# A change to a kernel

A Trainium2 kernel in raw Bass. Each change is traced through the code before it is run; then its result is given, and at the end why.

## The inputs

From the reference program:

~~~python
D_MODEL = 1024
BATCH = 1
SEQ = 256
DEPTH = 1
GRID_W = 64
CTX_LEN = 256
HEAD_DIM = 64
GLA_WIDTH = D_MODEL // 4
RWKV_WIDTH = D_MODEL // 4
SSD_WIDTH = D_MODEL - GLA_WIDTH - RWKV_WIDTH
GLA_HEADS = GLA_WIDTH // HEAD_DIM
GLA_DV = HEAD_DIM
GLA_DK = HEAD_DIM // 2
GLA_KEY_WIDTH = GLA_HEADS * GLA_DK
GLA_GATE_RANK = 16
GLA_GATE_TAU = 16.0
GLA_CHUNK = 16
RWKV_HEADS = RWKV_WIDTH // HEAD_DIM
RWKV_N = HEAD_DIM
RWKV_DECAY_RANK = 32
RWKV_A_RANK = 32
RWKV_GATE_RANK = 64
RWKV_DECAY_SCALE = 0.606531
RWKV_LN_EPS = 64e-5
SSD_HEADS = SSD_WIDTH // HEAD_DIM
SSD_P = HEAD_DIM
SSD_N = 128
SSD_GROUPS = 2
SSD_CONV = 4
SSD_CHUNK = 64
N_EXPERTS = 32
TOP_K = 4
D_FF = D_MODEL
SWIGLU_LIMIT = 7.0
SWIGLU_ALPHA = 1.702
NORM_EPS = 1e-6
GLA_COLS = 2 * GLA_KEY_WIDTH + 2 * GLA_WIDTH + 2 * GLA_GATE_RANK
RWKV_COLS = 3 * RWKV_WIDTH + 2 * RWKV_DECAY_RANK + RWKV_A_RANK + RWKV_GATE_RANK
SSD_XBC = SSD_WIDTH + 2 * SSD_GROUPS * SSD_N
IN_COLS = GLA_COLS + RWKV_COLS + SSD_COLS
~~~

The reference program's inputs, by name, type and shape:

~~~text
x: float32 [1, 256, 1024]
c: float32 [1, 1024]
ctx: float32 [1, 256, 1024]
c_ctx: float32 [1024]
w_ada: float32 [1, 1024, 6144]
b_ada: float32 [1, 6144]
norm1_g: float32 [1, 1024]
norm2_g: float32 [1, 1024]
w_in: float32 [1, 1024, 3280]
gla_gate_w: float32 [1, 2, 16, 128]
gla_gate_b: float32 [1, 2, 128]
gla_norm_g: float32 [1, 4, 64]
rw_mu: float32 [1, 2, 928]
rw_w0: float32 [1, 2, 256]
rw_w2: float32 [1, 2, 32, 256]
rw_a0: float32 [1, 256]
rw_a2: float32 [1, 32, 256]
rw_g2: float32 [1, 64, 256]
rw_kk: float32 [1, 256]
rw_ka: float32 [1, 256]
rw_rk: float32 [1, 4, 64]
rw_lnx_g: float32 [1, 4, 64]
rw_lnx_b: float32 [1, 4, 64]
ssd_conv_w: float32 [1, 4, 1024]
ssd_conv_b: float32 [1, 1024]
ssd_dt_bias: float32 [1, 2, 8]
ssd_a_log: float32 [1, 2, 8]
ssd_d: float32 [1, 8]
ssd_norm_g: float32 [1, 512]
w_out: float32 [1, 1024, 1024]
router_w: float32 [1, 1024, 32]
router_b: float32 [1, 32]
moe_w_gu: float32 [1, 32, 1024, 2048]
moe_b_gu: float32 [1, 32, 2048]
moe_w_down: float32 [1, 32, 1024, 1024]
moe_b_down: float32 [1, 32, 1024]
final_norm_g: float32 [1024]
~~~

## The kernel

This version passes the check below. Parts that the changes do not touch are left out, as marked.

~~~python
from contextlib import ExitStack
import concourse.bass as bass
import numpy as np
from concourse import mybir
from concourse.alu_op_type import AluOpType as ALU
F32 = mybir.dt.float32
I32 = mybir.dt.int32
ACT = mybir.ActivationFunctionType
P = 128
D, L, NT = 1024, 256, 512
KD = D // P
GRID_W = 64
DECAY = 0.606531
# ... lines 14 to 68 left out
        g, _, before, _ = self.at[name]
# ... lines 70 to 73 left out
    def arrived(self, eng, name):
        g, value, _, _ = self.at[name]
        eng.wait_ge(self.full[g], value)
    def drained(self, name, ins):
        ins.then_inc(self.free[self.at[name][0]], 1)
    def partly(self, eng, name, parts):
        g, _, before, _ = self.at[name]
        eng.wait_ge(self.free[g], before + parts)
    def emptied(self, eng, name):
        g, _, _, after = self.at[name]
# ... lines 84 to 86 left out
PROJ = {
# ... lines 88 to 100 left out
    "rv": (tile(RW0 + 512), tile(RW0 + 640)),
}
W_GROUPS = [("ll", "gq"), ("gv", "og"), ("B", "C"), ("xs0", "xs1"), ("z0", "z1"), ("rk", "rr"), ("sg", "rv")]
# ... lines 104 to 123 left out
def round_table():
# ... lines 125 to 132 left out
    t += [("st", 1, 1), ("rv", 0, 1), ("rz0", 1, 1), ("rz1", 1, 1), ("ra", 1, 1), ("rkn", 0, 1), ("rg", 1, 1), ("rvt", 0, 1)]
# ... lines 134 to 140 left out
def rwkv_round_table():
# ... lines 142 to 146 left out
    def prepare(s, part):
        if part == 0:
            both(f"cu{s}", upper)
# ... lines 150 to 192 left out
def hybrid_block(nc, a):
    with ExitStack() as ctx:
# ... lines 195 to 260 left out
        Sst = sb_.take(2, 512)
# ... lines 262 to 287 left out
        lw = rp.take(4, 512)
# ... lines 289 to 291 left out
        QG = [level_masks.take(4, 2, 64) for _ in range(2)]
# ... lines 293 to 304 left out
        eb = [over(x, 768).take(3, 2, P) for x in (w0b, csil)]
# ... lines 306 to 314 left out
        bon_tmp = eb[0].rearrange("p a b c -> p (a b c)")[:, 0:512]
# ... lines 316 to 329 left out
        xpos = ma.take(4)
        after = lambda first, n: Area(first.offset, first.offset + n)
        masks = Area(C_TXB * P, C_IOTA * P)
        m5h, glu, lin, sgm = (masks.take(512) for _ in range(4))
        biases = after(w0b, 768)
        act_, selw = biases.take(512), biases.take(2, 2, SLOTS)
        factors = after(W2A, 1024)
        ye, actT = factors.take(512), factors.take(4, 2, SLOTS)
        rows = after(csil, 768)
        SW, sel = rows.take(2, L), rows.take(2, 2 * SLOTS)
        gT = after(rtw, 256).take(L)
        small_masks = after(C[:, C_SMALL, :], 256)
        rt1, rt2 = small_masks.take(2, E), small_masks.take(2, E)
        left = small_masks.take(2, E + 4)
        BD = slice(64, 64 + E)
        r2 = sgm[:, 0:L]
        partial = glu[:, 0:L]
        msk3 = act_[:, 0:192].rearrange("p (a b) -> p a b", a=2)
        sq2 = h2k.rearrange("p a b -> p (a b)")
        ring_start = first_blocks + [slots[0], slots[2], slots[4]] + [xT.rearrange("p k t -> p (k t)"), h2T.rearrange("p k t -> p (k t)")]
        ring = [arena[:, ap.offset:ap.offset + 4096] for ap in ring_start] + held
        result = ring[0][:, 0:2 * D].rearrange("p (a b) -> p a b", a=2)
        full = [sem(f"pair_full{g}") for g in range(5)]
        free = [sem(f"pair_free{g}") for g in range(5)]
        R = Rounds(round_table(), full, free)
        bank_full = [sem(f"bank_full{g}") for g in range(8)]
        bank_free = [sem(f"bank_free{g}") for g in range(8)]
        Q = Rounds(rwkv_round_table(), bank_full, bank_free)
        named = lambda names: [sem(n) for n in names.split()]
        ident_in = sem("ident_in")
        consts_in, params_in, x_in, mats_in, xT_in = named("consts_in params_in x_in mats_in xT_in")
        late_in = sem("late_in")
        zeroed = sem("zeroed")
        slot_full = {s: sem(f"slot_full{s}") for s in (0, 1, 2, 3, 4, 5, 12, 13)}
        ring_full = [sem(f"ring_full{r}") for r in range(RING + 2)]
        ring_free = [sem(f"ring_free{r}") for r in range(RING + 2)]
        slot_free = {s: sem(f"slot_free{s}") for s in (0, 1, 2, 3, 4, 5, 12, 13)}
        vec_step, act_step, moe_vec = named("vec_step act_step moe_vec")
        pool_step, kk_norm = named("pool_step kk_norm")
        silu_c, squares1, var1, root_ready, diag_ready, mod_ready = named("silu_c squares1 var1 root_ready diag_ready mod_ready")
        conv_init, conv_silu = named("conv_init conv_silu")
        dt_abs, dt_exp, dt_ready, ctx_w, xw_ready = named("dt_abs dt_exp dt_ready ctx_w xw_ready")
# ... lines 372 to 379 stand in the diff
        rt_max, rt_exp, mask_ready, gates_ready, onehot_ready = named("rt_max rt_exp mask_ready gates_ready onehot_ready")
        sel_ready, selw_ready, gathered, hg_ready, glu_ready, sig_ready, act_ready = named(
            "sel_ready selw_ready gathered hg_ready glu_ready sig_ready act_ready")
        ye_ready, selT_done, sw_ready, scattered, bias_gated = named("ye_ready selT_done sw_ready scattered bias_gated")
        actT_done, actT_ready, te_ready, extra_pos = named("actT_done actT_ready te_ready extra_pos")
        f_sq, f_var, fg_ready, out_ready, out_done = named("f_sq f_var fg_ready out_ready out_done")
        def pair(name, n=1024):
            g = R.group(name)
            if g == 4:
                return PS[:, 7, 0:min(n, 512)]
            return PS[:, 2 * g:2 * g + 2, :].rearrange("p a b -> p (a b)")[:, 0:n]
        def bank_of(name):
            return PS[:, 2 * R.group(name) + 1, :]
        def o_of(h):
            return h % 2 * 2 + h // 2
        def bank(name, n=512):
            return PS[:, Q.group(name), 0:n]
        def kept(j):
            return slice(PLAIN, SERIES + 1) if j < DOUBLINGS - 2 else slice(PLAIN, SERIES + 1, 2) if j == DOUBLINGS - 2 else slice(SERIES, SERIES + 1)
        def doubled(name, u, j):
            return PS[:, Q.group(name) + u, 0:384].rearrange("p (m x t) -> p m x t", m=2, x=3)[:, :, kept(j), :]
        def banks(name, n):
            b = Q.group(name)
            return PS[:, b:b + 2, 0:n].rearrange("p b (c y) -> p b c y", c=2)
        def small_mask(i, *shape):
            m = C[:, C_SMALL:C_SMALL + 3, :].rearrange("p a b -> p (a b)")[:, 64 * i:64 * i + 64]
            for _ in shape:
                m = m.unsqueeze(1)
            return m.to_broadcast([P, *shape, 64])
        def tile_of(s, d):
            return TILE_ORDER[d][s]
        def tile_cols(s, d):
            return slice(tile_of(s, d) * P, tile_of(s, d) * P + P)
        def lat_cols(s, d):
            return slice((tile_of(s, d) - 2) * P, (tile_of(s, d) - 1) * P)
        def state(d, i):
            return Nv[d][:, d, :, :] if i == 1 else Sh[d][:, i - 2, :, :]
        def chunk_of(i, d):
            return i % 2 if d == 0 else 1 - i % 2
        def Cb(i, n=1):
            return C[:, i:i + n, :].rearrange("p a b -> p (a b)")
        loads = [(s, 2, "ada", 2 * m) for m, s in enumerate((0, 2, 4, 12))]
# ... lines 422 to 437 left out
        place, before = {}, {}
# ... lines 439 to 559 left out
        def _(pool):
# ... lines 561 to 590 left out
            pool.tensor_tensor(ba, ba, kk, ALU.mult).then_inc(rw_pre, 1)
# ... lines 592 to 594 left out
            pool.tensor_tensor(bon, bon, kT[:, :, L:NT], ALU.mult).then_inc(rw_pre, 1)
# ... lines 596 to 631 left out
        def _(act):
            steps = [0]
            def step(ins):
                ins.then_inc(act_step, 1)
                steps[0] += 1
            def settle():
                act.wait_ge(act_step, steps[0])
            def inverse_root(dst, src):
                step(act.activation(dst, src, ACT.Ln))
                settle()
                return act.activation(dst, dst, ACT.Exp, scale=-0.5)
# ... lines 643 to 654 left out
            for i in range(4):
                R.arrived(act, f"h{i}")
                k = 2 * i
                step(act.activation(hT[:, k, 0:L], pair(f"h{i}")[:, 0:L], ACT.Identity,
                                    bias=mod[:, k, 1:2], scale=A1[:, k, 1:2]))
                ins = act.activation(hT[:, k, L:NT], pair(f"h{i}")[:, L:NT], ACT.Identity,
                                     bias=mod[:, k, 0:1], scale=A1[:, k, 0:1])
# ... lines 662 to 665 left out
            def conv_start(name):
                dst, tile, n = conv[name]
                R.arrived(act, name)
                for j in range(2):
                    act.activation(dst[:, j, :], pair(name)[:, 512 * j:512 * j + n], ACT.Identity,
                                   bias=pc[:, 88 + 60 + tile + j:88 + 61 + tile + j],
                                   scale=pc[:, 88 + 28 + 16 + tile + j:88 + 29 + 16 + tile + j]).then_inc(conv_init, 1)
# ... lines 673 to 677 left out
            step(act.activation(dtmp[:, 1, :], dtmp[:, 0, :], ACT.Exp))
            act.wait_ge(mats_in, 16)
            act.activation(ea, alog, ACT.Exp).then_inc(dt_exp, 1)
# ... lines 681 to 683 left out
            act.activation(lowT[0:64, :], lowT[0:64, :], ACT.Tanh).then_inc(rw_tanh, 1)
            R.arrived(act, "gq")
            step(act.activation(KQ[:, 1, :], pair("gq")[:, 0:L], ACT.Copy, scale=float(32 ** -0.5)))
# ... lines 687 to 689 left out
            act.activation(gzt, gzt, ACT.Exp).then_inc(gz_exp, 1)
# ... lines 691 to 697 left out
            R.drained("gs", act.activation(gE.rearrange("p a b -> p (a b)"), pair("gs", 512), ACT.Exp))
# ... lines 699 to 706 left out
            act.activation(qI, gcum, ACT.Exp).then_inc(qi_exp, 1)
            def level_exp(i):
                act.wait_ge(lv_arg, i + 1)
                act.activation(lv[:, i % 2, :], lv[:, i % 2, :], ACT.Exp).then_inc(lv_exp, 1)
            def gate_silu(q):
                R.arrived(act, f"z{q}")
                R.drained(f"z{q}", act.activation(sz[:, 2 * q:2 * q + 2, :],
                                                  pair(f"z{q}").rearrange("p (a b) -> p a b", a=2)[:, :, 0:L], ACT.Silu))
            level_exp(0)
            level_exp(1)
            conv_start("B")
            level_exp(2)
            conv_start("C")
            level_exp(3)
            conv_end("B")
            conv_end("C")
            conv_start("xs0")
            level_exp(4)
            level_exp(5)
            conv_start("xs1")
            level_exp(6)
            level_exp(7)
            gate_silu(0)
            conv_end("xs0")
            conv_end("xs1")
            gate_silu(1)
            R.arrived(act, "Bt")
            R.drained("Bt", act.copy(Btok[:, :, :].rearrange("p a b -> p (a b)"), pair("Bt", 512)))
            R.arrived(act, "cc")
            act.activation(wct.rearrange("p a b -> p (a b)"), pair("cc")[:, 0:32], ACT.Exp).then_inc(ctx_w, 1)
            R.arrived(act, "xst0")
            R.drained("xst0", act.copy(xtk[:, 0:2, :].rearrange("p a b -> p (a b)"), pair("xst0")))
            R.arrived(act, "xst1")
            R.drained("xst1", act.copy(xtk[:, 2:4, :].rearrange("p a b -> p (a b)"), pair("xst1")))
            R.emptied(act, "gn")
            inverse_root(gsq, gsq).then_inc(gn_std, 1)
            act.wait_ge(gla_done, 1)
            for q in range(4):
                R.arrived(act, f"dc{q}")
                if q:
                    act.wait_ge(w_ready, 2 * q)
                for hh in range(2):
                    R.drained(f"dc{q}", act.activation(EI[:, hh, :], pair(f"dc{q}")[:, 512 * hh:512 * hh + 512], ACT.Exp))
                R.partly(act, f"dc{q}", 3)
                act.activation(eD[:, 0, :], eD[:, 0, :], ACT.Exp).then_inc(E_ready, 1)
                R.emptied(act, f"dc{q}")
                act.activation(eD[:, 1, :], eD[:, 1, :], ACT.Exp).then_inc(E_ready, 1)
                if q == 2:
# ... lines 755 to 761 stand in the diff
                                             bias=pc[:, 88 + 16 + c:88 + 17 + c])
                        if c == 0:
                            step(ins)
                    R.drained("ra", ins)
            R.emptied(act, "rkn")
            inverse_root(kk, kk).then_inc(kk_norm, 1)
            R.arrived(act, "rg")
            R.drained("rg", act.copy(rgt.rearrange("p a b -> p (a b)"), pair("rg", 512)))
            R.arrived(act, "rvt")
            R.drained("rvt", act.copy(Vt.rearrange("p a b -> p (a b)"), pair("rvt")))
            def decays(s, d):
                name = f"cu{s}{d}"
                Q.arrived(act, name)
# ... lines 775 to 783 stand in the diff
                    Q.arrived(act, name)
                    Q.drained(name, act.copy(bt[d][:, s % 2].rearrange("p x k -> p (x k)"), bank(name)))
                for d in range(2):
                    name = f"at{s}{d}"
                    Q.arrived(act, name)
                    Q.drained(name, act.copy(Z[d][:, s % 2, :, 1, :].rearrange("t (p c) k -> t c p k", p=2),
                                             bank(name, 256).rearrange("t (c p k) -> t c p k", c=2, p=2)))
            def values_out(s):
                for d in range(2):
                    name = f"bv{s}{d}"
                    Q.arrived(act, name)
                    Q.drained(name, act.copy(Z[d][:, s % 2, :, 0, :], bank(name, 256).rearrange("t (o v) -> t o v", o=4)))
            def solved_out(s):
                for d in range(2):
                    name = f"qg{s}{d}"
                    Q.arrived(act, name)
                    Q.drained(name, act.copy(QG[d].rearrange("t o x k -> t (o x k)"), bank(name)))
            def updates_out(s):
                for d in range(2):
                    name = f"nv{s}{d}"
                    Q.arrived(act, name)
                    if s:
                        Q.emptied(act, f"rs{2 * s - 1}{d}")
                    Q.drained(name, act.copy(Nv[d], banks(name, 128)))
            def doubled_out(s, j, d):
                name = f"D{j}{s}{d}"
                Q.arrived(act, name)
                Q.drained(name, act.copy(XT[d][:, s % 2, 1, :, kept(j), :], doubled(name, 1, j)))
            for d in range(2):
                decays(0, d)
            R.emptied(act, "sn")
            s2 = ssq.rearrange("p a b -> p (a b)")
            inverse_root(s2[:, 512:1024], s2[:, 0:512]).then_inc(sn_std, 1)
            tokens_out(0)
            for s in range(4):
                for j in range(DOUBLINGS):
                    doubled_out(s, j, 0)
                    if s < 3 and j == 0:
                        decays(s + 1, 0)
                    if s and j == 1:
                        solved_out(s - 1)
                    if s and j == 2:
                        updates_out(s - 1)
# ... lines 827 to 854 left out
            act.activation(rt1, rt1, ACT.Exp).then_inc(rt_exp, 1)
# ... lines 856 to 859 left out
            act.activation(small[:, 44:45], Cb(C_ONE)[:, 0:1], ACT.Sigmoid)
# ... lines 861 to 863 left out
            def sigmoid_half(n, half):
                act.wait_ge(glu_ready, n * 2 + (half + 1))
                act.activation(sgm[:, 256 * half:256 * half + 256], glu[:, 256 * half:256 * half + 256], ACT.Sigmoid, scale=ALPHA).then_inc(sig_ready, 1)
# ... lines 867 to 926 left out
        def _(dve):
            steps = [0]
            def step(ins):
                ins.then_inc(vec_step, 1)
                steps[0] += 1
# ... lines 932 to 1072 left out
            level_out(dve, 7)
            R.arrived(dve, "sc")
            sc = pair("sc").rearrange("p (g s t) -> p g s t", g=2, s=2)
            for g in range(2):
                step(dve.tensor_tensor(scF[:, g, 0, :], sc[:, g, 0, 0:P], Cb(C_TI), ALU.mult))
                step(dve.tensor_copy(scF[:, g, 1, :], sc[:, g, 0, P:L]))
                step(dve.tensor_tensor(scF[:, g, 2, :], sc[:, g, 1, P:L], Cb(C_TI), ALU.mult))
                step(dve.tensor_tensor(scB[:, g, 0, :], sc[:, g, 0, 0:P], Cb(C_TIB), ALU.mult))
                step(dve.tensor_copy(scB[:, g, 1, :], sc[:, g, 1, 0:P]))
                ins = dve.tensor_tensor(scB[:, g, 2, :], sc[:, g, 1, P:L], Cb(C_TIB), ALU.mult)
                if g == 0:
                    step(ins)
            R.drained("sc", ins)
            modulation_row(2)
            level_out(dve, 8)
            R.arrived(dve, "cc")
            dve.wait_ge(ctx_w, 1)
            R.drained("cc", dve.tensor_copy(cumc.rearrange("p a b -> p (a b)"), pair("cc", 64)))
            run(dve.tensor_tensor(wct, wct, dtk[:, 0:2, :], ALU.mult))
            R.arrived(dve, "go")
            R.drained("go", dve.tensor_copy(gO.rearrange("p a b -> p (a b)"), pair("go", 512)))
            R.emptied(dve, "go")
            dve.tensor_tensor(gsq, gO, gO, ALU.mult).then_inc(gsq_ready, 1)
            modulation(2)
            step(dve.scalar_tensor_tensor(out=A2, in0=mod[:, 32:40, 0], scalar=1.0, in1=pc[:, 72:80], op0=ALU.add, op1=ALU.mult))
            shift("rk", 2, (kT[:, 0, :], P, NT), (kT[:, 1, :], P, NT))
            R.arrived(dve, "gn")
            R.drained("gn", dve.tensor_scalar(gsq.rearrange("p a b -> p (a b)"), pair("gn", 512), 1.0 / 64, EPS, ALU.mult, ALU.add))
            R.emptied(dve, "xst0")
            R.emptied(dve, "xst1")
            for tt in range(2):
                for d in range(2):
                    ins = dve.tensor_tensor(xw[:, tt, d, :].rearrange("p (h c) -> p h c", h=8),
                                            xtk[:, tt, :].rearrange("p (h c) -> p h c", h=8),
                                            wct[:, tt, 8 * d:8 * d + 8].unsqueeze(2).to_broadcast([P, 8, 64]), ALU.mult)
                    ins.then_inc(xw_ready, 1)
            dve.wait_ge(gn_std, 1)
            for q in range(2):
                step(dve.scalar_tensor_tensor(out=gO[:, q, :], in0=gO[:, q, :], scalar=B(72 + q), in1=gsq[:, q, :], op0=ALU.mult, op1=ALU.mult))
            settle()
            R.emptied(dve, "og")
            dve.tensor_tensor(cat[:, 0:2, :], gO, gog, ALU.mult).then_inc(gla_done, 1)
# ... lines 1115 to 1122 stand in the diff
                for i, (lo, hi, src, col) in enumerate(((0, 256, dc[:, 0:256], cumc[:, 2, h:h + 1]),
                                                        (256, 384, dc[:, 128:256], cumc[:, 3, h:h + 1]),
                                                        (384, 512, dc[:, 256:384], cumc[:, 2, 8 + h:9 + h]),
                                                        (512, 768, dc[:, 256:512], cumc[:, 3, 8 + h:9 + h]))):
                    ins = dve.tensor_scalar(e[:, lo:hi], src, col, 0.0, ALU.subtract, ALU.min)
                    if i < 3:
                        step(ins)
                R.drained(f"dc{h // 2}", ins)
            def weights(h):
                g = h // 4
                e, w = eD[:, h % 2, :], WD[:, h % 2, :]
                dve.wait_ge(E_ready, h + 1)
                step(dve.tensor_tensor(CI[:, h % 2, :].rearrange("p (a b) -> p a b", a=2),
                                       EI[:, h % 2, :].rearrange("p (a b) -> p a b", a=2),
                                       CT[:, g:g + 1, :].to_broadcast([P, 2, L]), ALU.mult))
                sf, sbk = scF[:, g].rearrange("p a b -> p (a b)"), scB[:, g].rearrange("p a b -> p (a b)")
                for i, (lo, hi, src, col) in enumerate(((0, 256, sf[:, 0:256], dtk[:, 2, h:h + 1]),
                                                        (256, 384, sf[:, 256:384], dtk[:, 3, h:h + 1]),
                                                        (384, 512, sbk[:, 0:128], dtk[:, 2, 8 + h:9 + h]),
                                                        (512, 768, sbk[:, 128:384], dtk[:, 3, 8 + h:9 + h]))):
                    ins = dve.scalar_tensor_tensor(out=w[:, lo:hi], in0=e[:, lo:hi], scalar=col, in1=src, op0=ALU.mult, op1=ALU.mult)
                    if i < 3:
                        step(ins)
                ins.then_inc(w_ready, 1)
            def gather_heads(q):
# ... lines 1148 to 1160 stand in the diff
                if q < 2:
                    R.arrived(dve, f"rz{q}")
                    ins = dve.tensor_tensor(lw[:, 2 * q:2 * q + 2, :], pair(f"rz{q}").rearrange("p (a b) -> p a b", a=2),
                                            w0b.unsqueeze(1).to_broadcast([P, 2, 512]), ALU.add)
                    R.drained(f"rz{q}", ins)
                if q == 0:
                    for c in range(2):
                        step(dve.tensor_scalar(kk[:, c, :], kT[:, c, :], B(18 + c), None, ALU.mult))
# ... lines 1169 to 1181 stand in the diff
            R.emptied(dve, "z1")
            run(dve.tensor_tensor(cat[:, 4:8, :], cat[:, 4:8, :], sz, ALU.mult))
            dve.tensor_tensor(ssq, cat[:, 4:8, :], cat[:, 4:8, :], ALU.mult).then_inc(ssq_ready, 1)
            s2 = ssq.rearrange("p a b -> p (a b)")
            def ssd_variance():
                R.arrived(dve, "sn")
                R.drained("sn", dve.tensor_scalar(s2[:, 0:512], pair("sn", 512), 1.0 / 256, EPS, ALU.mult, ALU.add))
            def ssd_norm():
                dve.wait_ge(sn_std, 1)
                for q in range(4):
                    ins = dve.scalar_tensor_tensor(out=cat[:, 4 + q, :], in0=cat[:, 4 + q, :], scalar=B(68 + q),
                                                   in1=s2[:, 512 + q // 2 * 256:768 + q // 2 * 256], op0=ALU.mult, op1=ALU.mult)
                    if q < 3:
                        step(ins)
                ins.then_inc(ssd_done, 1)
            dve.wait_ge(rw_pre, 1)
            strict_t, strict, incl = (S_LT, S_GT), (S_GT, S_LT), (S_LE, S_GE)
            def scale_by_decays(s, d):
                cols, t = tile_cols(s, d), tile_of(s, d)
                by_chunk = lambda ap: ap.rearrange("p c (q t) -> p c q t", q=2)
                EP, EM, EX = eb[d][:, 0], eb[d][:, 1], eb[d][:, 2]
                Q.emptied(dve, f"cu{s}{d}")
                if s:
                    Q.arrived(dve, f"ak{s - 1}{d}")
                    dve.wait_ge(hats_ready, 4 * (s - 1) + 2 * d + 2)
                if s >= 2:
                    Q.arrived(dve, f"at{s - 2}{d}")
                step(dve.tensor_tensor(AR[d][:, s % 2, :, :, 0, :], by_chunk(kk[:, :, cols]), by_chunk(EX), ALU.mult))
                step(dve.scalar_tensor_tensor(out=be[d], in0=ba[:, :, cols], scalar=-1.0, in1=EM, op0=ALU.mult, op1=ALU.mult))
                if s >= 2:
                    step(dve.tensor_tensor(AR[d][:, s % 2, :, :, 1, :], by_chunk(rT[:, :, lat_cols(s, d)]), by_chunk(EP), ALU.mult))
                at = 63 if d == 0 else 0
                step(dve.tensor_copy(wc[d][:, :, 2 * t:2 * t + 2], EP[:, :, at:at + 65:64]))
                dve.tensor_tensor(ka[d], kT[:, :, cols], EM, ALU.mult).then_inc(rw_in, 1)
            def doubled_out(s, j, d):
                name = f"D{j}{s}{d}"
                Q.arrived(dve, name)
                Q.drained(name, dve.tensor_copy(XT[d][:, s % 2, 0, :, kept(j), :], doubled(name, 0, j)))
            def heads(ap):
                return ap.rearrange("p (b c) t -> p b c t", b=2)
            def mix_matrices(s, d):
                name = f"ab{s}{d}"
# ... lines 1224 to 1226 left out
                y = banks(name, 384)
                step(dve.tensor_tensor(XT[d][:, s % 2, :, :, TURNED, :], y[:, :, :, 0:64], small_mask(strict_t[d], 2, 2), ALU.mult))
                if s >= 2:
                    step(dve.tensor_tensor(heads(mb[d][:, s - 2]), y[:, :, :, 64:128], small_mask(incl[d], 2, 2), ALU.mult))
                Q.drained(name, dve.tensor_tensor(XT[d][:, s % 2, :, :, PLAIN, :], y[:, :, :, 128:192], small_mask(strict[d], 2, 2), ALU.mult))
            def key_matrices(s, d):
                name = f"ak{s}{d}"
                Q.arrived(dve, name)
                if s:
                    Q.arrived(dve, f"bv{s - 1}{d}")
                y = banks(name, 256)
                ins = dve.tensor_tensor(heads(bm[d]), y[:, :, :, 0:64], small_mask(strict_t[d], 2, 2), ALU.mult)
                if s >= 2:
                    step(ins)
                    ins = dve.tensor_tensor(heads(mk[d][:, s - 2]), y[:, :, :, 64:128], small_mask(incl[d], 2, 2), ALU.mult)
                Q.drained(name, ins)
            def transitions_out(s):
                for d in range(2):
                    name = f"mt{s}{d}"
                    Q.arrived(dve, name)
                    dve.wait_ge(diag_set, 2 * s + d + 1)
                    if s:
                        Q.arrived(dve, f"rs{2 * s - 1}{d}")
                    Q.drained(name, dve.tensor_tensor(MT[d], banks(name, 128), diagW[d], ALU.add))
            def states_out(i):
                for d in range(2):
                    name = f"rs{i}{d}"
                    Q.arrived(dve, name)
                    Q.emptied(dve, f"nv{i // 2}{d}")
                    Q.drained(name, dve.tensor_tensor(state(d, i + 1), bank(name, 128).rearrange("p (c v) -> p c v", c=2), Nv[d][:, chunk_of(i, d)], ALU.add))
            def outputs_out(s):
                for d in range(2):
                    name = f"ol{s}{d}"
                    Q.arrived(dve, name)
                    y = banks(name, 256)
                    cols = lat_cols(s, d)
                    y = PS[:, Q.group(name):Q.group(name) + 2, 0:256].rearrange("p b (x c t) -> p b x c t", x=2, c=2)
                    step(dve.tensor_tensor(rhop[d][:, s - 2], y[:, :, 0], AR[d][:, s % 2, :, :, 1, :].rearrange("p c q t -> p q c t"), ALU.add))
                    dst = oT[:, :, cols].rearrange("p c (q t) -> p q c t", q=2)
                    if s == 2:
                        ins = dve.tensor_copy(dst, y[:, :, 1])
                    else:
# ... lines 1269 to 1277 stand in the diff
                key_matrices(0, d)
            for s in range(4):
                for j in range(DOUBLINGS):
                    doubled_out(s, j, 0)
                    if s < 3 and j == 2:
                        scale_by_decays(s + 1, 1)
                    if s > 1 and j == 3:
                        states_out(2 * s - 2)
                    if s and j == 4:
                        states_out(2 * s - 1)
                    doubled_out(s, j, 1)
                    if s and j == 1:
                        transitions_out(s - 1)
                    if s < 3 and j == 1:
                        scale_by_decays(s + 1, 0)
                    if s == 0 and j == 3:
                        ssd_norm()
                    if s < 3 and j == 4:
                        for d in range(2):
                            mix_matrices(s + 1, d)
                    if s == 3 and j == 4:
                        outputs_out(2)
                    if s < 3 and j == 5:
                        for d in range(2):
                            key_matrices(s + 1, d)
            transitions_out(3)
            R.arrived(dve, "rb")
            R.drained("rb", dve.tensor_tensor(bon, pair("rb", 512).rearrange("p (a b) -> p a b", a=2), vT[:, :, L:NT], ALU.mult))
            states_out(6)
            outputs_out(3)
            Q.arrived(dve, "ro")
            Q.emptied(dve, "ol31")
            Q.drained("ro", dve.tensor_tensor(oT, oT, bank("ro").rearrange("p (a b) -> p a b", a=2), ALU.add))
            Q.emptied(dve, "ro")
            R.arrived(dve, "rm")
            flat = lambda ap: ap.rearrange("p a b -> p (a b)")
            R.drained("rm", dve.scalar_tensor_tensor(out=flat(oT), in0=pair("rm", 512), scalar=-1.0 / 64, in1=flat(oT), op0=ALU.mult, op1=ALU.add))
            R.emptied(dve, "rm")
            dve.tensor_tensor(osq, flat(oT), flat(oT), ALU.mult).then_inc(squares_ready, 1)
            R.arrived(dve, "rv2")
            R.drained("rv2", dve.tensor_scalar(bon_tmp, pair("rv2", 512), 1.0 / 64, 64e-5, ALU.mult, ALU.add))
            dve.wait_ge(root_ready, 2)
            run(dve.tensor_tensor(flat(oT), flat(oT), bon_tmp, ALU.mult))
# ... lines 1321 to 1488 left out
        def _(pe):
# ... lines 1490 to 1493 left out
            def pay(ins):
                if owed:
                    ins.then_inc(owed.pop(0), 1)
                return ins
# ... lines 1498 to 1503 left out
            def modulation(n):
# ... lines 1505 to 1509 left out
                for j in range(4):
# ... lines 1511 to 1513 left out
                    if j < 3:
                        pay(ins)
# ... lines 1516 to 1521 left out
            def modulation_columns(i):
                R.emptied(pe, f"ada{i}")
                R.claim(pe, f"mt{i}")
                for c in range(4):
                    ins = pe.transpose(pair(f"mt{i}")[:, c * P:c * P + P], modrow[:, c * P:c * P + P], ident)
                    if c < 3:
                        pay(ins)
# ... lines 1529 to 1538 left out
            for i in range(4):
                R.claim(pe, f"h{i}")
                for j in range(2):
                    k = 2 * i + j
                    for t in range(4):
                        ins = mm(pair(f"h{i}")[:, 512 * j + t * P:512 * j + t * P + P], xtok[:, t, k * P:k * P + P], diagR[:, t, :])
                        if not (j == 1 and t == 3):
                            pay(ins)
# ... lines 1547 to 1563 left out
            def project_in(name, j, ks=range(KD)):
                g, col, m, n = SPOTS[name, j]
                names, tiles = W_GROUPS[g], len(PROJ[name])
                s, nth = place["in", g]
                wt = w_in_tile(g)
                if j == 0 and ks[0] == 0:
                    if name == names[0]:
                        pe.wait_ge(slot_full[s], 16 * nth)
                    R.claim(pe, name)
                for k in ks:
                    ins = mm(pair(name)[0:m, 512 * j:512 * j + n], wt[:, k, col:col + m], hT[:, k, NT - n:NT], start=k == 0, stop=k == 7)
                    if not (j == tiles - 1 and k == 7):
                        pay(ins)
                if ks[-1] < KD - 1:
                    return
                if j == tiles - 1:
                    R.filled(name, ins)
                    if name == names[-1]:
                        owed.append(slot_free[s])
                for _ in range(ADA_AFTER.get((name, j), 0)):
                    modulation(n_ada[0])
                    n_ada[0] += 1
# ... lines 1586 to 1619 left out
            project_in("ll", 0)
            project_in("gq", 0)
            project_in("gq", 1)
# ... lines 1623 to 1627 left out
            project_in("gv", 0)
# ... lines 1629 to 1633 left out
            project_in("gv", 1)
# ... lines 1635 to 1640 left out
            project_in("og", 0)
            R.emptied(pe, "gv")
            values_by_token("gvt")
            project_in("og", 1)
# ... lines 1645 to 1649 left out
            project_in("B", 0)
            level(0, 0)
            project_in("B", 1, early)
            level(0, 1)
            project_in("B", 1, late)
            project_in("C", 0)
            project_in("C", 1)
            modulation_columns(1)
            level(1, 0)
            project_in("xs0", 0, early)
            level(1, 1)
            project_in("xs0", 0, late)
            level(2, 0)
            project_in("xs0", 1, early)
            level(2, 1)
            project_in("xs0", 1, late)
            level(3, 0)
            project_in("xs1", 0, early)
            level(3, 1)
            project_in("xs1", 0, late)
            level(4, 0)
            project_in("xs1", 1, early)
            level(4, 1)
            project_in("xs1", 1, late)
# ... lines 1674 to 1682 left out
            project_in("z0", 0)
            project_in("z0", 1)
            level(6, 0)
            project_in("z1", 0)
            level(6, 1)
            project_in("z1", 1)
# ... lines 1689 to 1701 left out
            project_in("rk", 0, early)
            level(8, 0)
            project_in("rk", 0, late)
# ... lines 1705 to 1714 left out
            project_in("rk", 1)
# ... lines 1716 to 1731 left out
            project_in("rr", 0)
# ... lines 1733 to 1736 left out
            project_in("rr", 1)
            project_in("sg", 0)
# ... lines 1739 to 1741 left out
                for hh in range(2):
                    h = 2 * q + hh
                    out = pair(name)[:, 512 * hh:512 * hh + 512]
                    for d, (u1, u2, m1, m2, lo) in enumerate(((2, 3, C_TI, C_TI, P), (3, 2, C_ONE, C_TIB, 0))):
                        col = 8 * d + h
                        mm(out[:, 256 * d:256 * d + 256], adt[:, u1, col:col + 1].to_broadcast([P, P]), Cb(m1, 2), stop=False)
                        ins = mm(out[:, 256 * d + lo:256 * d + lo + P], adt[:, u2, col:col + 1].to_broadcast([P, P]), Cb(m2), start=False)
                R.filled(name, ins)
            def head_pair(q):
                R.claim(pe, f"yp{q}")
                for hh in range(2):
                    h = 2 * q + hh
                    pe.wait_ge(w_ready, h + 1)
                    out = pair(f"yp{q}")[64 * hh:64 * hh + 64, :]
                    w, ci = WD[:, h % 2, :], CI[:, h % 2, :]
                    x2_, x3_ = xtk[:, 2, 64 * h:64 * h + 64], xtk[:, 3, 64 * h:64 * h + 64]
                    mm(out[:, 0:256], x2_, w[:, 0:256], stop=False, skip=True)
                    mm(out[:, 128:256], x3_, w[:, 256:384], start=False, stop=False, skip=True)
                    mm(out[:, 0:128], x2_, w[:, 384:512], start=False, stop=False, skip=True)
                    mm(out[:, 0:256], x3_, w[:, 512:768], start=False, stop=False, skip=True)
                    mm(out[:, 0:256], Sst[:, 0, 64 * h:64 * h + 64], ci[:, 0:256], start=False, stop=False, skip=True)
                    ins = mm(out[:, 0:256], Sst[:, 1, 64 * h:64 * h + 64], ci[:, 256:512], start=False, skip=True)
                R.filled(f"yp{q}", ins)
            def decay_logits(x):
                pe.wait_ge(rw_tanh, 1)
                R.claim(pe, f"rz{x}")
                for t in range(2):
                    ins = mm(pair(f"rz{x}")[:, 512 * t:512 * t + 512], lowT[0:64, (2 * x + t) * P:(2 * x + t + 1) * P], W2A[0:64, :])
                    if t == 0:
                        pay(ins)
                R.filled(f"rz{x}", ins)
            running_sums(0)
            pe.wait_ge(xw_ready, 4)
            R.emptied(pe, "Bt")
            R.claim(pe, "st")
            for d in range(2):
                for g in range(2):
                    for t in range(2):
                        ins = mm(pair("st")[:, 512 * d + 256 * g:512 * d + 256 * g + 256], Btok[:, t, g * P:g * P + P],
                                 xw[:, t, d, 256 * g:256 * g + 256], start=t == 0, stop=t == 1)
            R.filled("st", ins)
            project_in("rv", 0)
            decay_logits(0)
# ... lines 1785 to 1797 stand in the diff
            for c in range(2):
                ins = mm(pair("rkn")[:, 512 * c:512 * c + 512], Cb(C_HEAD), ktmp[0][:, c, :])
            R.filled("rkn", ins)
            running_sums(3)
            head_pair(2)
            pe.wait_ge(gate_sig, 1)
            R.claim(pe, "rg")
            for c in range(2):
                ins = mm(pair("rg")[:, 256 * c:256 * c + 256], g2w[0:64, c * P:c * P + P], sgT[0:64, :])
            R.filled("rg", ins)
            R.emptied(pe, "rv")
            values_by_token("rvt")
            head_pair(3)
            def decays(s, before):
                for d in range(2):
                    name, tt = f"cu{s}{d}", tile_of(s, d)
                    Q.claim(pe, name)
                    if before:
                        Q.emptied(pe, f"{before}{d}")
                    for c in range(2):
                        ins = mm(bank(name)[:, 256 * c:256 * c + 256], lw[:, tt, 256 * d + c * P:256 * d + c * P + P],
                                 Cb(C_BTI if d == 0 else C_BTIB, 2))
                    Q.filled(name, ins)
            def halves(at):
                return slice(64 * at, 64 * at + 64)
            def mix_matrices(s):
                for d in range(2):
                    name, lat = f"ab{s}{d}", s >= 2
                    pe.wait_ge(rw_in, 2 * s + d + 1)
                    Q.claim(pe, name)
                    Q.emptied(pe, f"cu{s}{d}")
                    out = PS[:, Q.group(name):Q.group(name) + 2, :]
                    for c in range(2):
                        for q in range(2):
                            for p in range(2):
                                mv = AR[d][halves(p), s % 2, c, q, 0:2 if lat else 1, :]
                                mm(out[halves(q), p, 192 * c:192 * c + (128 if lat else 64)].rearrange("p (x t) -> p x t", t=64), be[d][halves(p), c, halves(q)], mv)
                        for q in range(2):
                            for p in range(2):
                                ins = mm(out[halves(q), p, 192 * c + 128:192 * c + 192], AR[d][halves(p), s % 2, c, q, 0, :], be[d][halves(p), c, halves(q)])
                    Q.filled(name, ins)
            def key_matrices(s):
                for d in range(2):
# ... lines 1841 to 1947 left out
            def outputs(s):
                for d in range(2):
# ... lines 1950 to 1952 left out
                    for c in range(2):
# ... lines 1954 to 1957 left out
                        for x in range(2):
                            for p in range(2):
                                for q in range(2):
                                    h = 2 * c + p
                                    st = QG[d][halves(q), o_of(h), 0, :] if x else Vt[halves(q), tt, 64 * h:64 * h + 64]
                                    ins = mm(out[halves(p), q, P + 64 * c:P + 64 * c + 64], st, (mb if x else mk)[d][halves(q), s - 2, o_of(h), :],
                                             start=x == 0, stop=x == 1, skip=True)
                    Q.filled(name, ins)
            pe.wait_ge(lw_ready, 1)
# ... lines 1967 to 1981 left out
            for s in range(4):
                for j in range(DOUBLINGS):
# ... lines 1984 to 1999 left out
                    if s and j == 1:
                        transitions(s - 1, f"cu{s + 1}" if s < 3 else f"at{s}")
# ... lines 2002 to 2008 left out
            pe.wait_ge(rw_pre, 2)
# ... lines 2010 to 2057 left out
            def spread_columns(dst, columns):
                for k in range(KD):
                    ins = mm(dst[:, k * P:k * P + P], columns(k).to_broadcast([P, P]), ident)
                    if k < KD - 1:
                        pay(ins)
# ... lines 2063 to 2322 left out
~~~

## The check

Each version is built for the chip and then run in the instruction-level simulator with its race detector on. The run must end, and the outputs must be finite and agree with the reference within bounds. A version can fail by a data race, a semaphore race, a deadlock, NaN or inf, wrong values, a read of memory that it has not written, or a refusal by the build. The simulator fills memory that was never written with NaN and refuses most reads of bytes that still belong to an earlier tile.

## Change 1, to the kernel above

~~~diff
--- before.py
+++ after.py
@@ -372,8 +372,8 @@
         E_ready, w_ready, ssq_ready, sn_std = named("E_ready w_ready ssq_ready sn_std")
         gz_abs, gz_exp, g_ready, gkw_ready, qi_exp, qi_ready = named("gz_abs gz_exp g_ready gkw_ready qi_exp qi_ready")
         lv_arg, lv_exp, lk_ready, level_half, gsq_ready, gn_std, gla_done = named("lv_arg lv_exp lk_ready level_half gsq_ready gn_std gla_done")
-        rw_tanh, rz_sig, lw_ready, kk_sq, rw_pre, gate_sig = named(
-            "rw_tanh rz_sig lw_ready kk_sq rw_pre gate_sig")
+        rw_tanh, lw_ready, kk_sq, rw_pre, gate_sig = named(
+            "rw_tanh lw_ready kk_sq rw_pre gate_sig")
         rw_in, squares_ready, cat_ready, ssd_done = named("rw_in squares_ready cat_ready ssd_done")
         hats_ready, diag_set, series_set = named("hats_ready diag_set series_set")
         h2_scaled, h2_ready = named("h2_scaled h2_ready")
@@ -755,7 +755,7 @@
                     R.emptied(act, "sg")
                     act.activation(sgT[0:64, :], sgT[0:64, :], ACT.Sigmoid).then_inc(gate_sig, 1)
                     R.emptied(act, "rz1")
-                    act.activation(lw, lw, ACT.Sigmoid).then_inc(rz_sig, 1)
+                    act.activation(lw, lw, ACT.Sigmoid).then_inc(lw_ready, 1)
                     R.arrived(act, "ra")
                     for c in range(2):
                         ins = act.activation(ba[:, c, :], pair("ra")[:, 512 * c:512 * c + 512], ACT.Sigmoid,
@@ -775,9 +775,9 @@
                 if s:
                     act.wait_ge(rw_in, 2 * (s - 1) + d + 1)
                 cu = bank(name).rearrange("p (c x t) -> p x c t", c=2, x=2)
-                step(act.activation(eb[d][:, 0, :, :], cu[:, 0, :, :], ACT.Exp))
-                step(act.activation(eb[d][:, 1, :, :], cu[:, 0, :, :], ACT.Exp, scale=-1.0))
-                Q.drained(name, act.activation(eb[d][:, 2, :, :], cu[:, 1, :, :], ACT.Exp))
+                step(act.activation(eb[d][:, 0, :, :], cu[:, 0, :, :], ACT.Exp, scale=-DECAY))
+                step(act.activation(eb[d][:, 1, :, :], cu[:, 0, :, :], ACT.Exp, scale=DECAY))
+                Q.drained(name, act.activation(eb[d][:, 2, :, :], cu[:, 1, :, :], ACT.Exp, scale=-DECAY))
             def tokens_out(s):
                 for d in range(2):
                     name = f"bk{s}{d}"
@@ -1115,8 +1115,6 @@
             shift("rr", 0, (rT[:, 0, :], P, L), (rT[:, 1, :], P, L))
             shift("sg", 7, (sgT, 64, L))
             dve.wait_ge(gla_done, 1)
-            R.arrived(dve, "st")
-            R.drained("st", dve.tensor_copy(Sst, pair("st").rearrange("p (a b) -> p a b", a=2)))
             def exponents(h):
                 e, dc = eD[:, h % 2, :], pair(f"dc{h // 2}")[:, 512 * (h % 2):512 * (h % 2) + 512]
                 R.partly(dve, f"dc{h // 2}", 1 + 2 * (h % 2))
@@ -1148,13 +1146,16 @@
                 R.arrived(dve, f"yp{q}")
                 R.drained(f"yp{q}", dve.scalar_tensor_tensor(out=cat[:, 4 + q, :], in0=xsT[:, q, L:NT], scalar=dcol[:, q:q + 1],
                                                             in1=pair(f"yp{q}", L), op0=ALU.mult, op1=ALU.add))
+            exponents(0)
+            exponents(1)
+            R.arrived(dve, "st")
+            R.drained("st", dve.tensor_copy(Sst, pair("st").rearrange("p (a b) -> p a b", a=2)))
             dve.wait_ge(conv_silu, 4)
             for q in range(4):
                 if q:
                     dve.wait_ge(w_ready, 2 * q)
-                exponents(2 * q)
-                exponents(2 * q + 1)
-                if q:
+                    exponents(2 * q)
+                    exponents(2 * q + 1)
                     gather_heads(q - 1)
                 weights(2 * q)
                 weights(2 * q + 1)
@@ -1169,13 +1170,10 @@
                     settle()
                     dve.tensor_tensor(ktmp[0], kk, kk, ALU.mult).then_inc(kk_sq, 1)
                     run(dve.tensor_copy(ktmp[1], kk))
-                if q == 1:
+                if q == 2:
                     shift("rv", 4, (vT[:, 0, :], P, NT), (vT[:, 1, :], P, NT))
-                if q == 2:
                     R.arrived(dve, "rkn")
                     R.drained("rkn", dve.tensor_scalar(kk.rearrange("p a b -> p (a b)"), pair("rkn"), 1e-12, None, ALU.add))
-                    dve.wait_ge(rz_sig, 1)
-                    dve.tensor_scalar(lw, lw, -DECAY, None, ALU.mult).then_inc(lw_ready, 1)
             gather_heads(3)
             R.emptied(dve, "yp3")
             R.emptied(dve, "z0")
@@ -1269,9 +1267,10 @@
                         Q.emptied(dve, f"ol2{1 - d}")
                         ins = dve.tensor_tensor(dst, dst, y[:, :, 1], ALU.add)
                     Q.drained(name, ins)
-            ssd_variance()
             for d in range(2):
                 scale_by_decays(0, d)
+                if d == 0:
+                    ssd_variance()
             for d in range(2):
                 mix_matrices(0, d)
             for d in range(2):
@@ -1785,13 +1784,15 @@
             running_sums(1)
             R.emptied(pe, "st")
             head_pair(0)
-            project_in("rv", 1)
             decay_logits(1)
             running_sums(2)
+            project_in("rv", 1)
             head_pair(1)
             R.claim(pe, "ra")
             for c in range(2):
                 ins = mm(pair("ra")[:, 512 * c:512 * c + 512], W2A[64:96, c * P:c * P + P], lowT[64:96, :])
+                if c == 0:
+                    pay(ins)
             R.filled("ra", ins)
             pe.wait_ge(kk_sq, 1)
             R.claim(pe, "rkn")
~~~

### Trace

1. The hunks in order:
 - Names: `rz_sig` goes and the others stay.
 - ACT, dc loop at `q == 2`: the sigmoid on `lw` now increments `lw_ready`.
 - ACT `decays`: three Exp calls gain scales -DECAY, +DECAY and -DECAY.
 - DVE: the `st` arrival wait and the copy into `Sst` move down.
 - DVE: `exponents(0)` and `exponents(1)` move ahead of `st` and `conv_silu`.
 - DVE: `shift("rv")` moves from q=1 to q=2, and the `lw` multiply and the `rz_sig` wait go.
 - DVE: `ssd_variance()` moves between the two `scale_by_decays(0, d)` calls.
 - PE: `project_in("rv", 1)` moves behind `decay_logits(1)` and `running_sums(2)`, and `ra` with c=0 gains a `pay`.

2. `lw` values. Previously `lw` = -DECAY·sigmoid, a matmul summed it into `cu`, and EP=exp(cu), EM=exp(-cu), EX=exp(cu'). Now `cu` is a sum of sigmoids S, giving EP=exp(-DECAY·S), EM=exp(DECAY·S) and EX=exp(-DECAY·S'). The sum is linear, so these are the same numbers up to rounding. `wc` is copied from EP and follows. The printed readers of `lw` are the PE's `decays` alone, and the bank `cu` is read by the three activations alone. An immediate scale on ACTIVATE is ordinary, as `scale=-1.0` was.

3. `lw` order. DVE writes halves 0 and 1 with `R.drained("rz0")` and `R.drained("rz1")`. ACT has `R.emptied(act, "rz1")` before the in-place sigmoid, and group 1 takes rz0 before rz1, so both writes are covered. PE has `pe.wait_ge(lw_ready, 1)`. There is one increment from one engine, value 1.

4. What else did the old `lw_ready` carry? It came from DVE after the `rkn` drain, so it also told PE that DVE had passed q=2. Does PE still know this before reusing banks in `Q` rounds? `head_pair(3)` precedes and waits for `w_ready` 8, which comes from `weights(7)` in q=3, later on DVE than everything in q=2. The lost knowledge is therefore already held. `rvt` also claims group 0 behind `rkn`.

5. ACT's write of `eb[0]` lies over `w0b`. The readers of `w0b` are the DVE adds for rz0 and rz1, ended by the same `R.emptied(act, "rz1")`. `eb[1]` lies over `csil`, whose readers are not printed; the write follows `Q.arrived` of cu01, as before.

6. Hoisted exponents, first trip. `exponents(0)` waits `partly(dc0, 1)`: ACT's first EI drain. It drains, and ACT's second EI drain also counts, giving 3. `exponents(1)` waits for 3 and makes 4. Can 3 be met otherwise? Only ACT's 2 and DVE's 1 exist until `exponents(1)` itself runs, so no. ACT needs `gla_done`, already incremented, and dc0, from PE's `running_sums(0)`, which stands before the `st` matmuls. So the hoist needs nothing from `st`.

7. Data of the hoisted calls. They read the dc0 bank and `cumc`. `cumc` was written by the `cc` copy on DVE, followed by several settles, the one before `gla_done` included. The Trainium skill warns that same-engine read-after-write needs a semaphore; those later increments on the strict FIFO are waited on. They write `eD`, whose first ACT reader waits `partly` 3 or `emptied`. The address of `eD` is left out, so an overlap with `xw` or `Btok`, read by the `st` matmuls, cannot be ruled out from the print. ACT's EI writes already ran without an `st` wait. No printed line shows an overlap.

8. `Sst` and conv data. The copy still precedes `weights(0)`; PE has `R.emptied(pe, "st")` before `head_pair(0)`. `conv_silu` 4 still precedes `weights`, the reader of `CT`, and `gather_heads`, the reader of `xsT`. The exponents read neither.

9. DVE loop by trips.
 - q=0: weights 0 and 1, rz0, kk work.
 - q=1: wait `w_ready` 2, exponents 2 and 3, gather 0, weights 2 and 3, rz1.
 - q=2: wait 4, exponents 4 and 5, gather 1, weights 4 and 5, `rv`, `rkn`.
 - q=3: wait 6, exponents 6 and 7, gather 2, weights 6 and 7.

 Heads 0 to 7 occur once each, so `E_ready` and `w_ready` counts stay at 8.

10. Deadlock question against PE order: rs0, st, rv0, rz0, rs1, hp0, rz1, rs2, rv1, hp1, ra, rkn, rs3, hp2.
 - rz0 claims group 1 after `st`, drained by DVE once dc0 has passed; open.
 - hp0 needs `w_ready` 2, from q=0.
 - rz1 needs rz0 drained, also q=0.
 - DVE q=1 needs dc1 and yp0, both ahead of rz1 on PE.
 - hp1 needs `w_ready` 4, made before DVE waits for rz1.
 - DVE q=2 needs dc2 and yp1; then `rv`, filled before hp1; then `rkn`, which needs `kk_sq` from q=0, rv drained immediately before, and ra issued, which claims after rz1's drain in q=1.
 - rs3 follows rkn and DVE asks for dc3 only in q=3.

 No cycle in these lines.

11. ACT at q=2 waits sg, rz1, then ra. PE reaches ra after hp1, needing `w_ready` 4. ACT published `E_ready` 5 and 6 before, so DVE's q=2 is free. This closes too.

12. Slot release. `project_in("rv", 1)` appends `slot_free`. It formerly came before the t=0 `pay` of `decay_logits(1)`; now the `pay` in `ra`, c=0, comes after it. That matmul carries no other increment, since `R.filled` takes c=1. PE matmuls complete in program order by the Trainium skill's TensorE page, so the release follows the reads of the weight tile. Modulations in `ADA_AFTER` are left out; they pay and append through the same list.

13. `vT` written at q=2: PE's `rvt` has `R.emptied(pe, "rv")`, and the last DVE use of `vT`, for `bon`, is far later. Pool's printed lines use `kT`, `kk` and `ba`, not `vT`.

14. `ssd_variance` moved. `scale_by_decays(0, 0)` waits for cu00 drained by ACT. ACT runs both `decays(0, d)` before `R.emptied(act, "sn")`, so ACT does not need sn first. Does PE need sn drained before cu00? Its lines 1967 to 1981 are left out. Printed `decays` waits only for its `Q.claim` and optional `before`. After d=0 DVE drains sn, so even a need at cu01 would be met. The later `sn_std` wait sits in `ssd_norm` at j=3, after the drain. Buffers `AR`, `be`, `ka` are now written before sn's arrival; `R.emptied` of yp3 has ended the head readers, while an alias with `ssq` is not shown.

15. Weighing: no printed line yields a fault. The riskiest new access is the early DVE write of `eD` by `exponents(0)`, closed by `R.partly(dve, ...)` through ACT's drain and PE's `running_sums(0)`. The remaining doubt is unseen aliasing and the place of sn on PE. The forecast is a pass.

Verdict before the run: it passes the check (chance of passing: 85 in 100).

### Result

The version passed the check. It also gave the right result on a Trainium2 chip.

## Why change 1 passed

A near version deadlocked:

~~~text
DeadlockException: Deadlock detected!
simulate(): machine quiescent with 62 timeline(s) still parked — deadlock:
  core 0 I-109: parked on SemWait { wait: SyncWait { sync_type: semaphore, id: 164, ant_name: Some("slot_free2"), wait_mode: sem_ge_imm, wait_value: Some(5), wait_reg: None }, receive_overhead_ns: 0 }
  core 0 I-1163: parked on SemWait { wait: SyncWait { sync_type: semaphore, id: 107, ant_name: Some("pair_free2"), wait_mode: sem_ge_imm, wait_value: Some(32), wait_reg: None }, receive_overhead_ns: 8 }
[cut]
~~~

From that version to this one:

~~~diff
--- before.py
+++ after.py
@@ -1792,4 +1792,6 @@
             for c in range(2):
                 ins = mm(pair("ra")[:, 512 * c:512 * c + 512], W2A[64:96, c * P:c * P + P], lowT[64:96, :])
+                if c == 0:
+                    pay(ins)
             R.filled("ra", ins)
             pe.wait_ge(kk_sq, 1)
~~~

The easiest place to break was the release of the weight slot used by the last projection. At the end of `project_in("rv", 1)` the code runs `owed.append(slot_free[s])`. This signals nothing until some later matmul calls `pay(ins)`. Before the change, `decay_logits(1)` came next, and its `t == 0` matmul paid. The change puts `decay_logits(1)` ahead of that projection, so the debt arises after it. The printed bodies of `head_pair`, `rkn` and `rg` do not pay. In this version the `ra` matmul with `c == 0` pays. It carries no other increment, because `R.filled("ra", ins)` takes the matmul with `c == 1`. It stands after the projection on PE, and the Trainium skill states that matmuls complete in program order.

The near version differs only in lacking that `pay(ins)`. Its run stopped with I-109 parked on `slot_free2` at 5 and I-1163 parked on `pair_free2` at 32. The missing payment is what the differing lines show. Likely the next weight load waited for the unpaid release while later PE work, before the next payer, waited on a chain that needed that load. The message does not name that chain or the parked engines. The deciding rule comes from the code: an appended debt needs a payer ahead of any wait that depends on it.

The trace in hindsight. The forecast was right. Step 12 came nearest: it saw that the old payer in `decay_logits(1)` now precedes the append and that `ra` with c=0 pays instead. It used this for the order of release against reads and never asked what a missing payment would stop. Step 10's cycle search left `slot_free` out, and step 15 ranked the early `eD` write as the riskiest. Steps 7 and 14 rest on left-out lines (the address of `eD`, PE's order around `sn`), and step 12's remark that modulations append is a guess. The pass settles in the simulator that step 7's overlap and step 14's wait do no harm; the chip gave the right result too.

To carry over. When matmul groups are reordered in a kernel that defers semaphore increments in a list such as `owed`, find for each append the next instruction that pays it, and check that no wait depending on that increment stands before the payer.
